# A change to a kernel

A Trainium2 kernel in raw Bass. Each change is traced through the code before it is run; then its result is given, and at the end why.

## The inputs

From the reference program:

~~~python
D_MODEL = 1024
BATCH = 1
SEQ = 256
DEPTH = 1
CHUNK = 64
POOL_GROUPS = 4
POOL_WINDOWS = (2, 4, 8, 16)
POOL_WIDTH = D_MODEL // 2
POOL_GROUP_DIM = POOL_WIDTH // POOL_GROUPS
SB_HEAD_DIM = 64
SB_HEADS = D_MODEL // 128
SB_WIDTH = SB_HEADS * SB_HEAD_DIM
SB_BLOCK = 128
MEM_LEN = 256
X_HEADS = 4
X_HEAD_DIM = D_MODEL // 16
X_WIDTH = X_HEADS * X_HEAD_DIM
N_BRANCHES = 3
D_FF = -(-8 * D_MODEL // (3 * 256)) * 256
RMS_EPS = 1e-6
IN_WIDTH = POOL_WIDTH + 3 * SB_WIDTH + X_WIDTH + N_BRANCHES * D_MODEL
HEAD_DIM = 64
MOBA_HEADS = 8
MOBA_BLOCK = 256
MOBA_TOPK = 3
DSA_HEADS = 8
DSA_MAX_TOPK = 256
IDX_HEADS = 8
IDX_DIM = 64
N_GROUPS = 4
EXPERTS_PER_GROUP = 8
N_EXPERTS = N_GROUPS * EXPERTS_PER_GROUP
EXPERT_TOPK = 2
EXPERT_FF = 512
DISPATCH_BLOCK = 256
Q_CHUNK = 128
ROPE_THETA = 10000.0
NEG = -1e30
MOBA_WIDTH = MOBA_HEADS * HEAD_DIM
DSA_WIDTH = DSA_HEADS * HEAD_DIM
IDX_SCALE = (IDX_HEADS * IDX_DIM) ** -0.5
IN_COLS = sum(IN_SIZES)
def setup_inputs(seed=0):
    out = dict(first_inputs(seed))
    for name, value in second_inputs(seed + 1).items():
        if name != "x":
            out[name + "_2"] = value
    return out
def setup_inputs(seed=0):
    import zlib
    import numpy as np
    out = dict(_drawn_inputs(seed))
    spreads = {}
    factors = {'pool_scale': 2.792,
     'norm_mem': 6.942,
     'norm_ffn_post': 3.063,
     'g_mix_2': 4.26,
     'g_ffn_2': 4.033,
     'b_group_2': 8.0,
     'b_expert_2': 16.01,
     'g_final_2': 8.093}
    for name, (base, spread) in spreads.items():
        noise = np.random.default_rng([zlib.crc32(name.encode()), seed]).standard_normal(out[name].shape)
        drawn = base * np.exp(spread * noise) if base else spread * noise
        out[name] = __import__('jax').numpy.asarray(drawn.astype(out[name].dtype))
    for name, factor in factors.items():
        out[name] = (out[name] * factor).astype(out[name].dtype)
    return out
~~~

## The kernel

This version passes the check below. Parts that the changes do not touch are left out, as marked.

~~~python
import numpy as np
import concourse.bass as bass
from concourse import mybir
F32 = mybir.dt.float32
F32R = mybir.dt.float32r
I32 = mybir.dt.int32
ACT = mybir.ActivationFunctionType
ALU = mybir.AluOpType
AX = mybir.AxisListType
P = 128
T = 256
TB = T // P
D = 1024
KC = D // P
# ... lines 15 to 18 left out
UNIT = 2048
UC = 256
# ... lines 21 to 29 left out
QUAD = 4
# ... lines 31 to 41 left out
    def put(name, value):
        a, b = TABLE[name]
        t[:, a:b] = value
# ... lines 45 to 77 left out
def unit_plan(a):
    units = []
    def add(name, w, c0, kc=KC, cols=UC, k0=0, **more):
        src = w[k0 * P:(k0 + kc) * P, c0:c0 + cols].rearrange("(c p) n -> p c n", p=P)
        units.append(dict(name=name, src=[(0, cols, src)], kc=kc, cols=cols, **more))
    kv, w_in = a["w_mem_kv"][0], a["w_in"][0]
    def add_wide(name, w, c0, p=0, **more):
        for j in range(2):
            add(name, w, c0, kc=KC // 2, cols=2 * UC, k0=KC // 2 * j, form="W", j=j, p=p, **more)
# ... lines 87 to 106 left out
        units.append(dict(name="down", src=[(0, D, src)], kc=2, cols=D, form="F", i=i))
# ... lines 108 to 115 left out
    units.append(dict(name="kiwi", kc=KC, cols=136, form="K",
                      src=[(0, DH, src[:, :, 3584:3584 + DH]), (DH, 136, src[:, :, 3584:3656])]))
    for name, c0, f in (("qi", 3072, "B"), ("kb", 2048, "B"), ("qb", 1536, "B"), ("vb", 2560, "W"),
# ... lines 119 to 122 left out
        for j in range(2):
            add(name, w2, c0 + UC * j, form=f, j=j)
    for p in range(4):
        add_wide("gate2", w2, 3656 + 2 * UC * p, p)
    for b, (w, o0) in enumerate((("w_proj_a_2", 0), ("w_proj_b_2", 4))):
# ... lines 128 to 134 stand in the diff
BY_VECTOR = ("merge", "u", "out", "out2", "q", "k", "xq")
BY_HALF = ()
FFN_BANKS = {"g": (0,), "u": (1,)}
def step_plan(units):
# ... lines 139 to 141 left out
    plan = []
# ... lines 143 to 190 left out
    for u in range(first["kiwi"], first["gate2"]):
# ... lines 192 to 195 left out
        if waiting:
            plan.append(("rope", *waiting.pop()))
        if units[u]["name"] in ROPED:
            waiting.append((ropes, u))
# ... lines 200 to 224 left out
    plan.append(("finish", 0))
    unit(b23)
    pieces(18, 19)
    plan += [("finish", 1), ("finish", 2)]
    unit(first["out2"])
# ... lines 230 to 237 stand in the diff
    plan = step_plan(units)
    U = len(units)
    G0 = next(u for u, x in enumerate(units) if x["name"] == "g")
    NF = FF // UC
    base = -(-nc.sbuf_base // 64) * 64
    at = base
    def put(name, shape, dt):
        nonlocal at
        t = nc.alloc_sbuf_tensor_at(name, shape, dt, offset=at)
        at += -(-4 * int(np.prod(shape[1:])) // 32) * 32
        return t
# ... lines 249 to 261 left out
    o_lo = put("o_lo", [P, 10, T], F32R)
    o_end = at
    h_at = at
    h = put("h", [P, TB, D], F32)
    gain_rows = [put(f"gain_row{i}", [P, D], F32) for i in range(2)]
# ... lines 267 to 273 stand in the diff
    minus_half = put("minus_half", [P, TB], F32)
    w_route = put("w_route", [P, KC, 36], F32)
    b_route = put("b_route", [P, 36], F32)
    softmax = put("softmax", [P, 16], F32)
    index_w = put("index_w", [P, TB, 8], F32)
# ... lines 279 to 284 left out
    ident = const("ident")
# ... lines 286 to 288 left out
    def temp(name, shape, dt=F32, at_=None):
        nonlocal where
        if at_ is None:
            at_ = where
            where += 4 * int(np.prod(shape[1:]))
            assert where <= temp_end, name
        return nc.alloc_sbuf_tensor_at(name, shape, dt, offset=at_)
# ... lines 296 to 305 left out
    gates_at = where
    gates = temp("gates", [P, 24, T])
    win = temp("win", [P, 4, CAUSAL], at_=arena_at)
    pool_w_sb = temp("pool_w_sb", [P, 4, P])
    mixed = temp("mixed", [P, 4, T], at_=gates_at + 16384 + 1024)
    x_f = temp("x_f", [P, KC, T], at_=gates_at)
    rstd_row = temp("rstd_row", [P, T], at_=arena_at + 6144)
# ... lines 313 to 319 stand in the diff
    where = heads_end
    kb, qb = (temp(n, [P, 4, T]) for n in ("kb", "qb"))
    vb = temp("vb", [P, TB, 512])
    ki = temp("ki", [P, T])
    score = temp("score", [P, CAUSAL])
# ... lines 325 to 335 left out
    n3 = nc.alloc_sbuf_tensor_at("n3", [P, TB, D], F32, offset=o_at)
    assert TABLE["sin"][1] - TABLE["later"][0] == TB * D
    n3g = nc.alloc_sbuf_tensor_at("n3g", [P, TB, KC, P], F32, offset=tab_at + 4 * TABLE["later"][0])
    n3T = nc.alloc_sbuf_tensor_at("n3T", [P, KC, T], F32, offset=o_at + 8192)
# ... lines 340 to 350 left out
    y_quad = moe("y_quad", [P, D], where=o_at + 16384)
# ... lines 352 to 365 left out
    gate_T = moe("gate_T", [P, QUAD, T], where=o_at + 16384)
    y_part = moe("y_part", [P, 2, UC])
    xg = moe("xg", [P, KC, P])
# ... lines 369 to 371 left out
    ps = nc.alloc_psum_tensor("ps", [P, 8, 512], F32)
    bank_of, banks_of, bank_before = {}, {}, {}
    turn, last_in = 0, {}
    for u, x in enumerate(units):
# ... lines 376 to 378 left out
        if x["name"] in BY_HALF or x["name"] == "merge":
            banks = (0, 1)
        elif x["name"] in ("g", "u"):
            banks = FFN_BANKS[x["name"]]
        elif x["form"] == "W":
            banks = x.get("banks", (turn % 2, (turn + 1) % 2))
# ... lines 385 to 388 left out
        for i, bank in enumerate(banks):
# ... lines 390 to 401 left out
    fourth_w = [extra_w1[:, :, :], extra_w3[:, :, :], even_w[2]]
    third_w = [t[:, :, :].rearrange("p s (c n) -> p (s c) n", c=b // 2) for t, b in zip(third, (KC, KC, 4))]
    def sem(name):
        return nc.alloc_semaphore(name)
# ... lines 406 to 413 left out
    in_mem, in_rows, in_ident, in_table, in_win, in_mix = (
        sem(f"in_{n}") for n in ("mem", "rows", "ident", "table", "windows", "mix"))
    in_x = [sem("in_x0"), sem("in_x1")]
    in_gain = [sem("in_gain0"), sem("in_gain1")]
    sq_ready, y_half, sq_half = sem("sq_part_ready"), sem("ffn_y_half"), sem("ffn_sq_half")
# ... lines 419 to 429 left out
    hg_ready, route_T, route_out = sem("hg_ready"), sem("route_T"), sem("route_out")
    vec_T = sem("vec_T")
# ... lines 432 to 434 left out
        sem(n) for n in ("z_done", "prep_done", "exp_done", "mid_ready", "mid_done", "expo_ready", "a_done",
                         "right_ready", "o_done", "pair_out"))
# ... lines 437 to 447 left out
    in_fourth = [sem(f"fourth_w{n}_in") for n in (1, 3, 2)]
# ... lines 449 to 451 left out
    hot_ready, xg_done, xg_ready, gt_done, gt_ready = (sem(n) for n in ("hot_ready", "xg_done", "xg_ready",
                                                                        "gt_done", "gt_ready"))
    e_w1 = sem("e_w1")
# ... lines 455 to 461 stand in the diff
    fin_ready = [sem("final_ready0"), sem("final_ready1")]
# ... lines 463 to 467 left out
    def wait_out(eng, u, half=1):
        if units[u]["name"] == "merge":
            eng.wait_ge(piece_out, piece_at[u] + len(units[u]["js"]) - 1 + half)
        elif units[u]["form"] == "W":
            eng.wait_ge(tok_out, 2 * wide_pair[u] + half + 1)
        elif units[u]["name"] in BY_VECTOR:
            eng.wait_ge(out_dve, outs(u, True))
        else:
            eng.wait_ge(out_act, outs(u, False))
# ... lines 477 to 490 left out
    def piece_ended(eng, m):
        u = piece_list[m][0]
        if m + 1 < len(piece_list) and piece_list[m + 1][0] == u:
            eng.wait_ge(piece_done, m + 1 - sum(v < u for v in piece_at))
# ... lines 495 to 501 stand in the diff
    def half_of(g, j):
        return g[:, 2 * j:2 * j + 2, :].rearrange("p a b -> p (a b)")
    def chunks_of(x, j):
        return x[:, 4 * (j // 2):4 * (j // 2) + 4, P * (j % 2):P * (j % 2) + P]
    def in_chunks(bank):
        return ps[:, bank, :].rearrange("p (a b) -> p a b", a=4)
# ... lines 508 to 516 left out
    def _(sp):
        def load(u):
            if u >= 3:
                sp.wait_ge(lo_ready, u - 2)
            kc, cols = units[u]["kc"], units[u]["cols"]
# ... lines 522 to 524 left out
        for tb in range(TB):
            sp.dma_start(h[:, tb, :], a["x"][0, P * tb:P * tb + P, :]).then_inc(in_x[tb], 16)
        for u in range(2):
            dst = ring[:, u, :].rearrange("p (c n) -> p c n", c=KC // 2)
            for half, landing in enumerate((half_in[u], landed[u])):
                part = slice(2 * half, 2 * half + 2)
                sp.dma_start(dst[:, part, :], units[u]["src"][0][2][:, part, :]).then_inc(landing, 16)
# ... lines 532 to 554 left out
        def expert_load(e, places, which, landing):
            src = sources[which][:, bass.ds(e, 1), :, :].rearrange("p e c n -> p (e c) n")
            sp.dma_start(places[which], src).then_inc(landing, 16)
        def half_load(which, half):
            n = (KC, KC, 4)[which] // 2
            part = slice(n * half, n * half + n)
            landing = (first_half, landed_w[0])[half][which]
            sp.dma_start(even_w[which][:, part, :], sources[which][:, 0, part, :]).then_inc(landing, 16)
# ... lines 563 to 576 left out
        sp.wait_ge(lo_ready, U - 2)
        expert_load(1, odd_w, 1, landed_w[1][1])
        sp.wait_ge(unit_done, U - 2)
        expert_load(2, third_w, 0, in_third3[0])
        sp.wait_ge(lo_ready, U)
        expert_load(1, odd_w, 2, landed_w[1][2])
        sp.wait_ge(unit_done, U - 1)
# ... lines 584 to 595 stand in the diff
        expert_load(4, even_w, 1, landed_w[0][1])
        sp.wait_ge(e_y, 1)
        expert_load(3, fourth_w, 2, in_fourth[2])
# ... lines 599 to 625 left out
        for tb in range(TB):
            sp.wait_ge(fin_ready[tb], 1)
            sp.dma_start(out[0, P * tb:P * tb + P, :], n3[:, tb, :]).then_inc(fin_out, 16)
        sp.wait_ge(fin_out, 32)
    @block.gpsimd
    def _(pool):
        nc.gpsimd.memset(minus_half[:, :], -0.5).then_inc(half_ready, 1)
        pool.wait_ge(half_ready, 1)
        def row_load(i, v):
            pool.dma_start(gain_rows[i][:, :], v.partition_broadcast(P)).then_inc(in_gain[i], 16)
# ... lines 636 to 652 left out
        def add_branch(g, b, j, ended, m):
            total = g[:, 2 * j:2 * j + 2, :].rearrange("p a b -> p (a b)")
            part = g[:, 8 * b + 2 * j:8 * b + 2 * j + 2, :].rearrange("p a b -> p (a b)")
            pool.wait_ge(piece_out, m + 1)
            nc.gpsimd.tensor_tensor(total, total, part, ALU.add).then_inc(ended, 1)
# ... lines 658 to 684 left out
    def _(pe):
        mm = nc.tensor.matmul
# ... lines 687 to 690 left out
        def unit(u):
            x = units[u]
            kc, cols, s = x["kc"], x["cols"], u % 3
# ... lines 694 to 710 left out
        def wide_unit(u, hi, lo):
# ... lines 712 to 714 left out
            for k in range(TB * 4):
                tb, c = (k % TB, k // TB) if u == 0 else (k // 4, k % 4)
                if j == 0 and c == 0 and bank_before[u][tb] is not None:
                    wait_out(pe, *bank_before[u][tb])
                if units[u]["name"] in ("out", "out2") and units[u]["p"] == 0 and c == 0:
# ... lines 720 to 725 stand in the diff
                tok = slice(P * tb, P * tb + P)
                last = three(ps[:, banks_of[u][tb], :], x_hi[:, 4 * j + c, tok], x_lo[:, 4 * j + c, tok],
# ... lines 728 to 731 left out
        def merge_unit(u, hi, lo):
            x, m0 = units[u], piece_at[u]
            kc, o = x["kc"], x["o0"]
            for i in range(len(x["js"])):
# ... lines 736 to 740 left out
                col = slice(2 * UC * (i // 2), 2 * UC * (i // 2) + 2 * UC)
                tok = slice(P * (i % 2), P * (i % 2) + P)
                for c in range(kc):
# ... lines 744 to 749 stand in the diff
                last = nc.tensor.transpose(ps[:, 2 + j, P * i:P * i + P],
                                           half_of((gates, gates2)[layer], j)[:, P * i:P * i + P], ident)
            last.then_inc(sum_T, 1)
        def dense(x, bank, hi, lo, part_ready=None):
            kc, cols = x["kc"], x["cols"]
# ... lines 755 to 826 left out
        def norm(n):
            if n == 0:
# ... lines 829 to 832 left out
                nc.tensor.transpose(ps[:, 7, 0:8], rows[0:8, :], ident[0:8, 0:8]).then_inc(vec_T, 1)
                for tb in range(TB):
                    pe.wait_ge(in_x[tb], 16)
                    for g in range(4):
                        for c in (2 * g, 2 * g + 1):
                            last = nc.tensor.transpose(
                                ps[:, 2 + g, T * (c % 2) + P * tb:T * (c % 2) + P * tb + P],
                                h[:, tb, P * c:P * c + P], ident)
                        if tb == 1:
                            last.then_inc(norm_T, 1)
# ... lines 843 to 851 stand in the diff
            q, kk, v, p0 = head_in(k)
            if k >= lo + 2:
# ... lines 854 to 900 left out
        def route_logits(r):
            pe.wait_ge(route_out, r + 1)
            if r == 0:
                pe.wait_ge(in_route, 64)
            half, tb = divmod(r, 2)
            for c in range(4 * half, 4 * half + 4):
                last = mm(ps[:, 6 + tb, 0:36], n3T[:, c, P * tb:P * tb + P], w_route[:, c, :], start=c == 0,
                          stop=c == KC - 1)
            if r == 3:
                last.then_inc(logit_done, 1)
        for step, *arg in plan:
# ... lines 912 to 933 left out
            elif step == "unit":
                u = arg[0]
                if units[u]["name"] == "merge":
                    if units[u]["b"] == 0:
                        pe.wait_ge(*((pool_out, 1) if u < G0 else (pair_out, 10)))
# ... lines 939 to 944 stand in the diff
                pe.wait_ge(f_ready, 1)
                for g in range(4):
                    dst = ps[:, 6, T * g:T * g + T] if g < 2 else ps[:, 7, T * (g - 2):T * (g - 2) + T]
                    col = slice(P * g, P * g + P)
                    mm(dst, p_tok[:, 0, col], win[:, g, 0:T], start=True, stop=False)
# ... lines 950 to 991 left out
            elif step == "index":
                pe.wait_ge(rope_done, 3)
                for i in (arg[0], arg[0] + 1):
                    p0 = DH * (i % 2)
                    q, kk, bank = qi[p0:p0 + DH, i // 2, :], ki[p0:p0 + DH, :], 4 + i % 2
                    if i >= 2:
# ... lines 998 to 1013 stand in the diff
            elif step == "finish":
                if arg[0] < 3:
                    turn_sum(arg[0], u // second_merge)
            elif step in ("piece", "topk", "select", "sigmoid"):
# ... lines 1018 to 1029 stand in the diff
        mm(ps[:, 4, EXPERTS:2 * EXPERTS], ones[:, :], chosen[:, 0, :], start=False, stop=True).then_inc(rank_done, 1)
        mm(ps[:, 7, 0:EXPERTS], ones[:, :], chosen[:, 0, :], start=True, stop=False)
        mm(ps[:, 7, 0:EXPERTS], ones[:, :], chosen[:, 1, :], start=False, stop=True).then_inc(count_done, 1)
        def quad_body(q):
            looped = not isinstance(q, int)
# ... lines 1035 to 1044 left out
            last.then_inc(xg_done, 1)
# ... lines 1046 to 1064 left out
            def add_to_tokens(e):
                if e == 0:
                    pe.wait_ge(gt_ready, q + 1)
                    pe.wait_ge(gt_rest, q + 1)
# ... lines 1069 to 1078 stand in the diff
            for e in range(QUAD):
                places, landing, arrived = place_of(e)
                done = pe.snap(e0 + e) if looped else e0 + e
                for n in range(2):
                    if not looped and q == 0 and e == 0:
                        pe.wait_ge(first_half[n], 16)
                    pe.wait_ge(landing[n], arrived)
                    for c in range(KC):
                        if e == 0 and n == 0 and c % 4 == 0:
                            pe.wait_ge((xg_part, xg_ready)[c // 4], q + 1)
# ... lines 1089 to 1115 left out
    def _(act):
        chain = [0]
        fn = nc.scalar.activation
        def link(ins):
            chain[0] += 1
            ins.then_inc(act_chain, 1)
            act.wait_ge(act_chain, chain[0])
        nc.scalar.add_instruction(mybir.InstLoadActFuncSet(act_func_set_id=EXP_AND_LN, ins=[], outs=[],
                                                           name=nc.get_next_instruction_name()))
# ... lines 1125 to 1131 stand in the diff
        next_split = [0]
        def split(u):
            while next_split[0] <= min(u, U - 1):
                split_one(next_split[0])
                next_split[0] += 1
        def split_one(u):
# ... lines 1138 to 1142 left out
            fn(w_hi[:, u % 3, 0:n], ring[:, u % 3, 0:n], ACT.Copy).then_inc(hi_ready, 1)
        def split_ffn(i, j):
# ... lines 1145 to 1150 left out
            fn(w_hi[:, s, :], ring[:, s, :], ACT.Copy).then_inc(hi_ready, 1)
        tokens = {"p": p_tok, "v": v1, "vb": vb, "va": va}
        def evacuate(u):
# ... lines 1154 to 1169 left out
            if name == "mk":
                fn(mk[:, 2 * j:2 * j + 2, :].rearrange("p a b -> p (a b)"), full, ACT.Copy).then_inc(out_act, 1)
# ... lines 1172 to 1174 left out
            elif name == "kiwi":
                act.wait_ge(sq_done, 4)
                link(fn(score_b[0][0:8, 0:T], full[0:8, T:2 * T], ACT.Copy, scale=512.0 ** -0.5))
                fn(prob_b[0][:, 0:T], full[:, 0:T], ACT.Copy).then_inc(out_act, 1)
            elif name in ROPED:
# ... lines 1180 to 1182 left out
                fn(prob_b[r % 2][:, :], full, ACT.Copy).then_inc(out_act, 1)
            else:
                raise ValueError(name)
        def squares(event, src, ready, junk=junk):
            for tb in range(TB):
                ready(tb)
                ins = fn(junk[:, :], src[:, tb, :], ACT.Square, accum_out=stat[:, event, tb:tb + 1])
                link(ins) if tb == 0 else ins.then_inc(sq_done, 1)
        def first_hi(g):
            act.wait_ge(norm_T, g + 1)
            for c in (2 * g, 2 * g + 1):
                ins = fn(x_hi[:, c, :], ps[:, 2 + g, T * (c % 2):T * (c % 2) + T], ACT.Copy, scale=vec[:, c:c + 1])
            ins.then_inc(xh_ready, 1)
        def split_half(u, half):
            part = slice(UNIT // 2 * half, UNIT // 2 * half + UNIT // 2)
            act.wait_ge((half_in[u], landed[u])[half], 16)
            fn(w_hi[:, u, part], ring[:, u, part], ACT.Copy).then_inc((hi_half, hi_ready)[half], 1)
        def memory_hi(g):
            act.wait_ge(f_ready, g + 1)
            fn(o_hi[:, 2 * g:2 * g + 2, :].rearrange("p a b -> p (a b)"),
               x_f[:, 2 * g:2 * g + 2, :].rearrange("p a b -> p (a b)"), ACT.Copy).then_inc(xh_ready, 1)
# ... lines 1204 to 1207 left out
        def scores(k):
            s = k % 2
            if kind(k) == "sb":
# ... lines 1211 to 1215 left out
                fn(score_b[s][:, 0:CAUSAL], score_b[s][:, 0:CAUSAL], ACT.Ln, bias=1.0).then_inc(exp_done, 1)
            else:
# ... lines 1218 to 1221 left out
                for tb in range(TB):
                    ins = fn(prob_b[s][:, c[tb]:c[tb + 1]], src[:, c[tb]:c[tb + 1]], ACT.Exp,
                             bias=softmax[:, 8 * s + tb:8 * s + tb + 1], scale=scale,
                             accum_out=softmax[:, 8 * s + 2 + tb:8 * s + 3 + tb])
                    link(ins) if tb == 0 else ins.then_inc(exp_done, 1)
        def middle(k):
            if k >= 12:
                act.wait_ge(mid_done, k + 1)
                fn(right_b[k % 2][:, 0:CAUSAL], ps[:, (6, 2)[k % 2], 0:CAUSAL], ACT.Copy).then_inc(right_ready, 1)
            if kind(k) == "sb":
                act.wait_ge(expo_ready, k + 1)
                fn(right_b[k % 2][:, 0:CAUSAL], expo_b[k % 2][:, 0:CAUSAL], ACT.Exp).then_inc(a_done, 1)
        used = 0
        for step, *arg in plan:
# ... lines 1236 to 1252 left out
            elif step == "residual":
# ... lines 1254 to 1266 left out
                for g in range(4):
                    act.wait_ge(norm_T, 4 * n + g + 1)
                    for c in (2 * g, 2 * g + 1):
                        ins = fn(x_hi[:, c, :], ps[:, 2 + g, T * (c % 2):T * (c % 2) + T], ACT.Copy,
                                 scale=vec[:, gain_at[n] + c:gain_at[n] + c + 1])
                    ins.then_inc(xh_ready, 1)
# ... lines 1273 to 1275 left out
            elif step == "unit":
# ... lines 1277 to 1281 left out
                if units[u]["name"] == "out":
                    half = units[u]["p"]
                    for tb in range(TB if units[u]["j"] else 0):
                        act.wait_ge(*((unit_done, u + 1) if tb else (tok_half, wide_pair[u] + 1)))
# ... lines 1286 to 1302 stand in the diff
                for b, j in arg[1]:
                    part = g[:, 8 * b + 2 * j:8 * b + 2 * j + 2, :].rearrange("p a b -> p (a b)")
                    fn(part, part, ACT.Sigmoid).then_inc(sig_ready, 1)
            elif step == "finish":
                j = arg[0]
                act.wait_ge(sum_T, (0 if used <= G0 else 4) + j + 1)
                fn(chunks_of(x_hi, j), in_chunks(2 + j), ACT.Copy).then_inc(sum_hi, 1)
            elif step == "row":
                pass
            elif step == "pool_window":
                act.wait_ge(pool_w, 1)
                for b in range(2):
                    ins = fn(mixed[:, 2 * b:2 * b + 2, :].rearrange("p a b -> p (a b)"), ps[:, 6 + b, :], ACT.Copy)
                    link(ins) if b == 0 else ins.then_inc(pool_mixed, 1)
# ... lines 1317 to 1321 left out
            elif step == "index":
                for i in (arg[0], arg[0] + 1):
# ... lines 1324 to 1326 left out
                    fn(score_b[i % 2][:, 0:CAUSAL], ps[:, 4 + i % 2, 0:CAUSAL], ACT.Relu).then_inc(ix_relu, 1)
            elif step == "ffn":
                def gate(i):
                    act.wait_ge(gate_out, i + 1)
                    fn(silu_g[:, :], silu_g[:, :], ACT.Silu).then_inc(out_act, 1)
# ... lines 1332 to 1342 left out
                used = G0 + 3 * NF
        act.wait_ge(root_done, mean_turn[moe_event])
# ... lines 1345 to 1354 stand in the diff
        def quad_body(q):
            e0 = act.snap(q * QUAD) if not isinstance(q, int) else 0
            act.wait_ge(xg_half, q + 1)
            fn(xg[:, 0:4, :].rearrange("p a b -> p (a b)"), ps[:, 4, :], ACT.Copy).then_inc(xg_part, 1)
            for e in range(QUAD):
                act.wait_ge(e_up, e0 + (e + 1))
                fn(silu_e[:, :], ps[:, 6, 0:P], ACT.Silu).then_inc(e_silu, 1)
                if e == 0:
                    act.wait_ge(gt_done, q + 1)
                    fn(gate_T[:, 0:2, :].rearrange("p a b -> p (a b)"), ps[:, 4, :], ACT.Copy).then_inc(gt_ready, 1)
                act.wait_ge(e_y, e0 + (e + 1))
                fn(y_part[:, e % 2, :], ps[:, 7, 0:UC], ACT.Copy).then_inc(e_yA, 1)
# ... lines 1367 to 1371 left out
        act.wait_ge(comb_done, n_pass * EXPERTS)
        for i in range(2):
# ... lines 1374 to 1381 stand in the diff
        fn(n3[:, 0, :], n3[:, 0, :], ACT.Copy, scale=stat[:, last_event, 6:7]).then_inc(fin_ready[0], 1)
    @block.vector
    def _(dve):
        chain = [0]
        v = nc.vector
        def link(ins):
            chain[0] += 1
            ins.then_inc(dve_chain, 1)
            dve.wait_ge(dve_chain, chain[0])
# ... lines 1391 to 1408 left out
        def flat(x):
            return x.rearrange("p a b -> p (a b)")
# ... lines 1411 to 1417 left out
        def take_row(n):
            dve.wait_ge(row_done, n + 1)
            ins = v.tensor_copy((first_row if n == 0 else rstd_row)[:, :], ps[:, 6 if n < 2 else 2, 0:T])
            if n == 0:
                ins.then_inc(first_kept, 1)
# ... lines 1423 to 1425 left out
            else:
                ins.then_inc(row_kept, 1)
                dve.wait_ge(row_kept, 1)
        def first_low(g):
            dve.wait_ge(xh_ready, g + 1)
            for c in (2 * g, 2 * g + 1):
                ins = v.scalar_tensor_tensor(x_lo[:, c, :], ps[:, 2 + g, T * (c % 2):T * (c % 2) + T], vec[:, c:c + 1],
                                             x_hi[:, c, :].bitcast(F32), ALU.mult, ALU.subtract)
            ins.then_inc(x_ready, 1)
        def split_half(u, half):
            part = slice(UNIT // 2 * half, UNIT // 2 * half + UNIT // 2)
# ... lines 1437 to 1439 left out
        def memory_full(g):
            dve.wait_ge(norm_T, 4 + g + 1)
            for c in (2 * g, 2 * g + 1):
                ins = v.scalar_tensor_tensor(x_f[:, c, :], ps[:, 2 + g, T * (c % 2):T * (c % 2) + T],
                                             vec[:, gain_at[1] + c:gain_at[1] + c + 1], rstd_row[:, :], ALU.mult,
                                             ALU.mult)
                link(ins) if c % 2 == 0 else ins.then_inc(f_ready, 1)
# ... lines 1447 to 1506 left out
        columns = ((0, P), (P, CAUSAL))
# ... lines 1508 to 1538 left out
        def weights(k):
# ... lines 1540 to 1546 left out
            else:
                cut = (0, T, 2 * T) if kd == "x" else (0, P, CAUSAL)
                link(v.reciprocal(softmax[:, 8 * s + 6:8 * s + 8], softmax[:, 8 * s + 2:8 * s + 4]))
                for tb in range(TB):
                    part = prob_b[s][:, cut[tb]:cut[tb + 1]]
                    ins = v.tensor_scalar(part, part, softmax[:, 8 * s + 6 + tb:8 * s + 7 + tb], None, ALU.mult)
                    link(ins) if tb == 0 else ins.then_inc(mid_ready, 1)
        def keep_past(k):
            if kind(k) == "sb":
                dve.wait_ge(a_done, k + 1)
                right = right_b[k % 2][:, 0:CAUSAL]
                v.tensor_tensor(right, right, const("keep"), ALU.mult).then_inc(right_ready, 1)
        def piece(m):
# ... lines 1560 to 1562 left out
            part, total = (flat(g[:, n + 2 * j:n + 2 * j + 2, :]) for n in (8 * b, 0))
            piece_ended(dve, m)
            v.tensor_tensor(part, part, ps[:, m % 2, :], ALU.mult).then_inc(piece_out, 1)
            if b == 1 and j >= 2:
# ... lines 1567 to 1569 left out
                v.tensor_tensor(total, total, part, ALU.add).then_inc(dve_sum, 1)
# ... lines 1571 to 1585 left out
        def ffn():
            def gate(i, done):
# ... lines 1588 to 1590 left out
                v.tensor_tensor(halves(silu_g[:, :]), halves(ps[:, 0, :]), row_twice, ALU.mult).then_inc(gate_out, 1)
            def up(i, done):
                dve.wait_ge(unit_done, done)
                v.tensor_tensor(halves(act_f[:, :]), halves(ps[:, 1, :]), row_twice, ALU.mult).then_inc(out_dve, 1)
                dve.wait_ge(out_dve, i + (outs(G0 - 1, True) + 1))
                dve.wait_ge(out_act, i + (outs(G0 - 1, False) + 1))
                v.tensor_tensor(act_f[:, :], act_f[:, :], silu_g[:, :], ALU.mult).then_inc(up_out, 1)
# ... lines 1598 to 1619 left out
            gate(0, G0 + 1)
            split(G0 + 3)
# ... lines 1622 to 1627 stand in the diff
        for step, *arg in plan:
            if step == "norm" and arg[0] == 0:
                dve.wait_ge(vec_T, 1)
                v.tensor_copy(vec[:, 0:8], ps[:, 7, 0:8]).then_inc(vec_ready, 1)
# ... lines 1632 to 1640 left out
                mean_square(norm_event[0])
            elif step == "memory":
# ... lines 1643 to 1649 stand in the diff
                    if g == 0:
                        take_row(1)
# ... lines 1652 to 1669 left out
            elif step == "unit":
# ... lines 1671 to 1683 left out
                if units[u]["name"] == "out" and units[u]["j"]:
# ... lines 1685 to 1687 left out
                    cols = slice(512 * half, 512 * half + 512)
# ... lines 1689 to 1697 left out
                elif units[u]["name"] == "out2" and units[u]["j"]:
# ... lines 1699 to 1701 left out
                    cols = slice(512 * half, 512 * half + 512)
                    for tb in range(TB):
                        dve.wait_ge(*((unit_done, u + 1) if tb else (tok_half, wide_pair[u] + 1)))
                        part = h[:, tb, cols]
# ... lines 1706 to 1711 stand in the diff
                for g in range(4):
                    src = ps[:, 6 + g // 2, T * (g % 2):T * (g % 2) + T]
                    gain = vec[:, 16 + g:17 + g]
                    link(v.tensor_scalar(o_hi[:, g, :], src, gain, None, ALU.mult))
                    ins = v.scalar_tensor_tensor(o_lo[:, g, :], src, gain, o_hi[:, g, :].bitcast(F32), ALU.mult,
                                                 ALU.subtract)
                    link(ins) if g < 3 else ins.then_inc(pool_out, 1)
            elif step == "heads":
                if max(sum(arg, [])) < 12:
# ... lines 1721 to 1723 left out
                    for part, ks in ((take_middle, arg[1]), (take_pair, arg[2]), (keep_past, arg[1]),
                                     (weights, arg[0])):
                        for k in ks:
                            part(k)
                else:
                    for part, ks in ((take_pair, arg[2]), (maxima, arg[0]), (weights, arg[0])):
                        for k in ks:
                            part(k)
# ... lines 1732 to 1741 stand in the diff
                for i in (arg[0], arg[0] + 1):
                    dve.wait_ge(ix_relu, i + 1)
                    for tb, (c0, c1) in enumerate(columns):
                        w, src = index_w[:, tb, i:i + 1], score_b[i % 2][:, c0:c1]
                        if i == 0:
                            ins = v.tensor_scalar(score[:, c0:c1], src, w, None, ALU.mult)
                        else:
                            ins = v.scalar_tensor_tensor(score[:, c0:c1], src, w, score[:, c0:c1], ALU.mult, ALU.add)
                        link(ins) if tb == 0 else ins.then_inc(ix_acc, 1)
# ... lines 1751 to 1760 left out
        dve.wait_ge(hg_ready, 4)
# ... lines 1762 to 1764 left out
        dve.wait_ge(sq_ready, 4)
# ... lines 1766 to 1768 left out
        for tb in range(TB):
# ... lines 1770 to 1787 left out
        for tb in range(TB):
            link(v.max(best8[:, tb, :], masked_e[:, tb, 0:EXPERTS]))
        link(v.tensor_copy(top2[:, :, 0:2], best8[:, :, 0:2]))
        for tb in range(TB):
# ... lines 1792 to 1820 left out
        def quad_body(q, i, again=None):
            looped = not isinstance(q, int)
# ... lines 1823 to 1827 left out
            for tb in range(TB):
                mine = rank[:, tb, bass.ds(at_e, QUAD)].unsqueeze(2).to_broadcast([P, QUAD, SLOTS])
                hot = one_hot[:, tb, :].rearrange("p (e s) -> p e s", e=QUAD)
# ... lines 1831 to 1846 stand in the diff
                v.tensor_tensor(hid[:, :].rearrange("p (b i) -> p i b", b=4),
                                silu_e[:, :].rearrange("p (i b) -> p i b", b=4),
                                ps[:, 6, P:2 * P].rearrange("p (i b) -> p i b", b=4), ALU.mult)\
# ... lines 1850 to 1852 left out
                if e == 0:
                    dve.wait_ge(gt_done, q + 1)
                    v.tensor_copy(flat(gate_T[:, 2:4, :]), ps[:, 5, :]).then_inc(gt_rest, 1)
# ... lines 1856 to 1867 left out
        for i in (1, 0):
            if i == 0:
# ... lines 1870 to 1878 stand in the diff
        link(v.tensor_reduce(stat[:, last_event, 0:2], sq_part[:, :, 0:2], AX.X, ALU.add))
        mean_square(last_event)
        dve.wait_ge(root_done, mean_turn[last_event])
        v.tensor_scalar(n3[:, 1, :], n3[:, 1, :], stat[:, last_event, 7:8], None, ALU.mult).then_inc(fin_ready[1], 1)
# ... lines 1883 to 1903 left out
~~~

## The check

Each version is built for the chip and then run in the instruction-level simulator with its race detector on. The run must end, and the outputs must be finite and agree with the reference within bounds. A version can fail by a data race, a semaphore race, a deadlock, NaN or inf, wrong values, a read of memory that it has not written, or a refusal by the build. The simulator fills memory that was never written with NaN and refuses most reads of bytes that still belong to an earlier tile.

## Change 1, to the kernel above

~~~diff
--- before.py
+++ after.py
@@ -128,7 +128,7 @@
         for j in (0, 2):
             add("merge", a[w][0], UC * j, kc=4, cols=2 * UC, form="M", js=range(j, j + 2), b=b, o0=o0)
     for p in range(2):
-        add_wide("out2", a["w_out_2"][0], 2 * UC * p, p, banks=(0, 1))
+        add_wide("out2", a["w_out_2"][0], 2 * UC * p, p, banks=(2 * p, 2 * p + 1))
     return units
 ROPED = ("kiwi", "qi", "kb", "qb", "ka", "qa")
 EXP_AND_LN = 6
@@ -230,8 +230,6 @@
     plan.append(("finish", 3))
     for j in range(1, 4):
         unit(first["out2"] + j)
-        plan.append(("route", j - 1))
-    plan.append(("route", 3))
     return plan
 def layers_kernel(nc, a, table, windows, out):
     units = unit_plan(a)
@@ -267,7 +265,7 @@
     assert at - h_at == 16384
     tab_at = at
     tab = put("tab", [P, TABLE_W], F32)
-    vec = put("vec", [P, 36], F32)
+    vec = put("vec", [P, 44], F32)
     ones = put("ones", [P, P], F32)
     stat = put("stat", [P, 8, 8], F32)
     sq_part = put("sq_part", [P, TB, 4], F32)
@@ -313,7 +311,7 @@
     first_row = temp("first_row", [P, T], at_=arena_at + 7168)
     junk = temp("junk", [P, D], at_=temp_at)
     mem_tok = temp("mem_tok", [P, TB, D], at_=gates_at + 8192)
-    rows = temp("rows", [36, P], at_=gates_at + 16384 + 5120)
+    rows = temp("rows", [44, P], at_=gates_at + 16384 + 5120)
     y_tok = temp("y_tok", [P, TB, D], at_=gates_at + 8192)
     silu_g = temp("silu_g", [P, 2 * T], at_=heads_end)
     act_f = temp("act_f", [P, 2 * T], at_=heads_end + 2048)
@@ -455,7 +453,7 @@
     e_up, e_silu, e_hid, e_hidT, e_y, e_yA = (sem(n) for n in (
         "e_up", "e_silu", "e_hid", "e_hidT", "e_y", "e_y_act"))
     gt_rest, xg_half = sem("gt_rest"), sem("xg_half")
-    bank_open, seeded = sem("residual_banks_open"), sem("residual_seeded")
+    seeded = sem("residual_seeded")
     sq_low, gain_high, sq_all = sem("final_sq_low"), sem("final_gain_high"), sem("final_sq_all")
     comb_done = sem("comb_done")
     fin_gain, fin_out = sem("final_gain"), sem("final_out")
@@ -495,7 +493,7 @@
         else:
             eng.wait_ge(unit_done, u + 1)
     N_ROPE = len(rope_of)
-    gain_at = (0, 8, 20, 28)
+    gain_at, route_gain = (0, 8, 20, 28), 36
     norm_event, post_event, moe_event, last_event = (0, 1, 3, 5), (2, 4), 6, 7
     out0, out20 = first["out"], first["out2"]
     mean_turn = {event: n + 1 for n, event in enumerate((0, 1, 3, 5, 6, 7))}
@@ -584,12 +582,14 @@
         expert_load(2, third_w, 1, in_third3[1])
         sp.wait_ge(unit_done, U)
         expert_load(2, third_w, 2, in_third3[2])
+        sp.wait_ge(route_T, 4)
+        sp.wait_ge(sq_ready, 4)
+        sp.wait_ge(seeded, 4)
+        sp.wait_ge(hg_ready, 4)
+        expert_load(3, fourth_w, 1, in_fourth[1])
         sp.wait_ge(logit_done, 1)
         sp.wait_ge(n3_ready, 2)
         expert_load(3, fourth_w, 0, in_fourth[0])
-        sp.wait_ge(seeded, 4)
-        sp.wait_ge(sq_ready, 4)
-        expert_load(3, fourth_w, 1, in_fourth[1])
         sp.wait_ge(e_w1, 1)
         expert_load(4, even_w, 0, landed_w[0][0])
         sp.wait_ge(e_up, 1)
@@ -720,6 +720,12 @@
                     if j == 0 and tb == 1:
                         turn_sum(3, u // out20)
                     pe.wait_ge(merged_ready, 4 * (u // out20) + 2 * j + tb + 1)
+                if units[u]["name"] == "out2" and c == 2:
+                    half = units[u]["p"]
+                    if (j, tb) == (1, 1):
+                        turn_residual(2 * half)
+                    elif (half, j, tb) == (1, 0, 0):
+                        turn_residual(1)
                 if u < 2 and tb == 0 and c % 2 == 0:
                     pe.wait_ge(*((lo_ready, u + 1) if c else (lo_half, u + 1)))
                     pe.wait_ge(x_ready, 2 * u + c // 2 + 1)
@@ -744,6 +750,15 @@
                     last = three(ps[:, m % 2, :], o_hi[:, o + c, tok], o_lo[:, o + c, tok], hi[:, c, col],
                                  lo[:, c, col], c == 0, c == kc - 1)
                 last.then_inc(piece_done if i + 1 < len(x["js"]) else unit_done, 1)
+        def turn_residual(r):
+            half, tb = divmod(r, 2)
+            wait_out(pe, out20 + 2 * half + 1, tb)
+            if r >= 2:
+                pe.wait_ge(route_out, r - 1)
+            for i in range(4):
+                c = 4 * half + i
+                last = nc.tensor.transpose(ps[:, 4 + r % 2, P * i:P * i + P], h[:, tb, P * c:P * c + P], ident)
+            last.then_inc(route_T, 1)
         def turn_sum(j, layer):
             pe.wait_ge((pool_sum, dve_sum)[j // 2], 2 * layer + j % 2 + 1)
             for i in range(4):
@@ -843,9 +858,9 @@
                 keep_warm(8, 0)
             else:
                 pe.wait_ge(in_mem, 16)
-                pe.wait_ge(in_rows, 64)
+                pe.wait_ge(in_rows, 80)
                 pe.wait_ge(vec_ready, 1)
-                nc.tensor.transpose(ps[:, 7, 0:36], rows[:, :], ident[0:36, 0:36]).then_inc(vec_T, 1)
+                nc.tensor.transpose(ps[:, 7, 0:44], rows[:, :], ident[0:44, 0:44]).then_inc(vec_T, 1)
                 for g in range(4):
                     turn_over(mem_tok, g)
         def scores(k, lo):
@@ -939,6 +954,9 @@
                     else:
                         pe.wait_ge(pair_out, 6 if u < G0 else 14)
                 unit(u)
+                if u == out20 + 2:
+                    route_logits(0)
+                    route_logits(1)
             elif step == "pool_window":
                 wait_out(pe, first["p"] + 1)
                 pe.wait_ge(in_win, 16)
@@ -998,16 +1016,6 @@
                         pe.wait_ge(ix_relu, i - 1)
                     mm(ps[:, bank, 0:P], q[:, 0:P], kk[:, 0:P], start=True, stop=True)
                     mm(ps[:, bank, P:CAUSAL], q[:, P:T], kk, start=True, stop=True).then_inc(ix_z, 1)
-            elif step == "route":
-                r = arg[0]
-                if r:
-                    route_logits(r - 1)
-                half, tb = divmod(r, 2)
-                pe.wait_ge(hg_ready, r + 1)
-                for i in range(4):
-                    c = 4 * half + i
-                    last = nc.tensor.transpose(ps[:, 2 + r, P * i:P * i + P], n3[:, tb, P * c:P * c + P], ident)
-                last.then_inc(route_T, 1)
             elif step == "memory":
                 if arg[0] == 0:
                     row(1)
@@ -1018,12 +1026,9 @@
                 pass
             else:
                 raise ValueError(step)
+        route_logits(2)
+        turn_residual(3)
         route_logits(3)
-        wait_out(pe, U - 1)
-        for g in range(4):
-            last = mm(ps[:, g, :].rearrange("p (a b) -> p a b", a=4), ones[:, :],
-                      ident.unsqueeze(1).to_broadcast([P, 4, P]), start=True, stop=True)
-        last.then_inc(bank_open, 1)
         pe.wait_ge(route_sel, 1)
         mm(ps[:, 4, 0:2 * EXPERTS], const("before"), chosen[:, :, :].rearrange("p b e -> p (b e)"), start=True,
            stop=False)
@@ -1069,10 +1074,11 @@
                     if not looped and q == 0:
                         pe.wait_ge(seeded, 4)
                 pe.wait_ge(e_yA, pe.snap(e0 + (e + 1)) if looped else e0 + e + 1)
-                for tb in range(TB):
+                for turn in range(TB):
                     for g in range(4):
+                        tb, at_g = (turn + g) % TB, UC * (g % 2)
                         part = slice(SLOTS * g, SLOTS * g + SLOTS)
-                        last = mm(ps[:, g, T * tb:T * tb + T], gate_T[part, e, P * tb:P * tb + P],
+                        last = mm(ps[:, 2 * (g // 2) + tb, at_g:at_g + UC], gate_T[part, e, P * tb:P * tb + P],
                                   y_part[part, e % 2, :], start=False, stop=True, tile_position=(SLOTS * g, 0),
                                   skip_group_check=True)
                 last.then_inc(comb_done, 1)
@@ -1125,7 +1131,7 @@
         act.dma_start(rows[0:8, :], a["norm_mix_pre"][0].rearrange("(r n) -> r n", n=P)).then_inc(in_pre, 16)
         act.dma_start(ident, table[:, 0:P]).then_inc(in_ident, 16)
         r = 8
-        for name, n in (("norm_mem", 8), ("pool_scale", 4), ("norm_ffn_pre", 8), ("g_mix_2", 8)):
+        for name, n in (("norm_mem", 8), ("pool_scale", 4), ("norm_ffn_pre", 8), ("g_mix_2", 8), ("g_ffn_2", 8)):
             act.dma_start(rows[r:r + n, :], a[name][0].rearrange("(r n) -> r n", n=P)).then_inc(in_rows, 16)
             r += n
         act.dma_start(pool_w_sb[:, :, :], a["w_pool_mix"][0].rearrange("g c d -> c g d")).then_inc(in_mix, 16)
@@ -1286,17 +1292,19 @@
                         fn(junk[:, 0:512], ps[:, banks_of[u][tb], :], ACT.Square, accum_out=sq_part[:, tb, half:half + 1])\
                             .then_inc(sq_tok[tb], 1)
                         act.wait_ge(sq_tok[tb], half + 1)
+                elif units[u]["name"] == "out2":
+                    half = units[u]["p"]
+                    for tb in range(TB if units[u]["j"] else 0):
+                        part = h[:, tb, 512 * half:512 * half + 512]
+                        wait_out(act, u, tb)
+                        fn(y_quad[:, 0:512], part, ACT.Square, accum_out=sq_part[:, tb, half:half + 1])\
+                            .then_inc(sq_ready, 1)
+                        fn(ps[:, banks_of[u][tb], :], part, ACT.Copy).then_inc(seeded, 1)
+                        act.wait_ge(sq_ready, 2 * half + tb + 1)
                 elif units[u]["name"] not in BY_VECTOR:
                     evacuate(u)
                 if (u + 3 < G0 or u >= G0 + 3 * NF) and not ending:
                     split(u + 3)
-            elif step == "route":
-                r = arg[0]
-                half, tb = divmod(r, 2)
-                act.wait_ge(hg_ready, r + 1)
-                fn(y_quad[:, 0:512], h[:, tb, 512 * half:512 * half + 512], ACT.Square,
-                   accum_out=sq_part[:, tb, half:half + 1]).then_inc(sq_ready, 1)
-                act.wait_ge(sq_ready, r + 1)
             elif step == "sigmoid":
                 wait_out(act, (first["merge"], second_merge)[arg[0]] - 1)
                 g = (gates, gates2)[arg[0]]
@@ -1345,10 +1353,6 @@
         for tb in range(TB):
             fn(n3g[:, tb, :, :], n3[:, tb, :].rearrange("t (p c) -> t c p", c=KC), ACT.Copy,
                scale=stat[:, moe_event, 6 + tb:7 + tb]).then_inc(n3_ready, 1)
-        act.wait_ge(bank_open, 1)
-        for g in range(4):
-            fn(ps[:, g, :].rearrange("p (a b) -> p a b", a=TB), h[:, :, UC * g:UC * g + UC], ACT.Copy)\
-                .then_inc(seeded, 1)
         act.wait_ge(route_in, 1)
         fn(exp_out[:, :, :].rearrange("p a b -> p (a b)"), exp_in[:, :, :].rearrange("p a b -> p (a b)"), ACT.Exp)\
             .then_inc(route_exp, 1)
@@ -1374,8 +1378,8 @@
             if i:
                 act.wait_ge(gain_high, 1)
             for tb in range(TB):
-                ins = fn(y_quad[:, 512 * i:512 * i + 512].rearrange("p (a b) -> p a b", a=2),
-                         ps[:, 2 * i:2 * i + 2, T * tb:T * tb + T], ACT.Square, accum_out=sq_part[:, tb, i:i + 1])
+                ins = fn(y_quad[:, 512 * i:512 * i + 512], ps[:, 2 * i + tb, :], ACT.Square,
+                         accum_out=sq_part[:, tb, i:i + 1])
                 link(ins) if tb == 0 else ins.then_inc((sq_low, sq_all)[i], 1)
         act.wait_ge(root_done, mean_turn[last_event])
         act.wait_ge(fin_gain, 1)
@@ -1622,6 +1626,11 @@
             up(0, G0 + 2)
             parts(0)
             ffn_loop(dve, triple)
+        def take_turned(r):
+            at_r = route_gain + 4 * (r // 2)
+            dve.wait_ge(route_T, r + 1)
+            v.tensor_tensor(chunks_of(n3T, r), in_chunks(4 + r % 2),
+                            vec[:, at_r:at_r + 4].unsqueeze(2).to_broadcast([P, 4, P]), ALU.mult).then_inc(route_out, 1)
         v.memset(ones[:, :], 1.0).then_inc(ones_ready, 1)
         dve.wait_ge(ones_ready, 1)
         used = 0
@@ -1643,7 +1652,7 @@
                 g = arg[0]
                 if g < 0:
                     dve.wait_ge(vec_T, 2)
-                    link(v.tensor_copy(vec[:, 8:36], ps[:, 7, 8:36]))
+                    link(v.tensor_copy(vec[:, 8:44], ps[:, 7, 8:44]))
                     dve.wait_ge(sq_done, 2)
                     mean_square(norm_event[1])
                 else:
@@ -1706,6 +1715,10 @@
                         v.tensor_tensor(part, part, ps[:, banks_of[u][tb], :], ALU.add).then_inc(tok_out, 1)
                         wait_out(dve, u, tb)
                         v.tensor_tensor(n3[:, tb, cols], part, gain_rows[0][:, cols], ALU.mult).then_inc(hg_ready, 1)
+                        if half or tb == 0:
+                            take_turned(2 * half + tb)
+                elif u == out20 + 2:
+                    take_turned(1)
             elif step == "pool_mix":
                 dve.wait_ge(in_table, 16)
                 dve.wait_ge(pool_p, 1)
@@ -1732,10 +1745,6 @@
             elif step == "ffn":
                 ffn()
                 used = G0 + 3 * NF
-            elif step == "route":
-                r = arg[0]
-                dve.wait_ge(route_T, r + 1)
-                v.tensor_copy(chunks_of(n3T, r), in_chunks(2 + r)).then_inc(route_out, 1)
             elif step == "rope":
                 rope(*arg)
             elif step == "index":
@@ -1831,16 +1840,19 @@
                 v.tensor_tensor(hot, slots, mine, ALU.is_equal).then_inc(hot_part, 1)
                 dve.wait_ge(hot_part, q * 2 + (tb + 1))
             if not looped:
+                dve.wait_ge(xg_done, 1)
+                v.tensor_copy(flat(xg[:, 4:8, :]), ps[:, 5, :]).then_inc(xg_ready, 1)
                 gate_weights()
             for tb in range(TB):
                 hot = one_hot[:, tb, :].rearrange("p (e s) -> p e s", e=QUAD)
                 gate = gate_e[:, tb, bass.ds(at_e, QUAD)].unsqueeze(2).to_broadcast([P, QUAD, SLOTS])
                 ins = v.tensor_tensor(gated_hot[:, tb, :].rearrange("p (e s) -> p e s", e=QUAD), hot, gate, ALU.mult)
             ins.then_inc(hot_ready, 1)
-            if not looped:
+            if looped:
+                dve.wait_ge(xg_done, q + 1)
+                v.tensor_copy(flat(xg[:, 4:8, :]), ps[:, 5, :]).then_inc(xg_ready, 1)
+            else:
                 count_passes()
-            dve.wait_ge(xg_done, q + 1)
-            v.tensor_copy(flat(xg[:, 4:8, :]), ps[:, 5, :]).then_inc(xg_ready, 1)
             for e in range(QUAD):
                 done = dve.snap(e0 + (e + 1)) if looped else e + 1
                 dve.wait_ge(e_silu, done)
@@ -1870,9 +1882,7 @@
                 dve.wait_ge(sq_low, 1)
             cols = slice(512 * i, 512 * i + 512)
             for tb in range(TB):
-                ins = v.tensor_tensor(n3[:, tb, cols].rearrange("p (a b) -> p a b", a=2),
-                                      ps[:, 2 * i:2 * i + 2, T * tb:T * tb + T],
-                                      gain_rows[1][:, cols].rearrange("p (a b) -> p a b", a=2), ALU.mult)
+                ins = v.tensor_tensor(n3[:, tb, cols], ps[:, 2 * i + tb, :], gain_rows[1][:, cols], ALU.mult)
             ins.then_inc((fin_gain, gain_high)[i], 1)
         dve.wait_ge(sq_all, 1)
         dve.wait_ge(fin_gain, 1)
~~~

### Trace

1. Hunks in order.
- `out2` banks become (0,1) for p=0 and (2,3) for p=1.
- The `route` plan steps go.
- `vec` and `rows` grow from 36 to 44; `in_rows` goes from 64 to 80; a fifth row DMA loads `g_ffn_2`; `route_gain` = 36.
- `bank_open` goes. `seeded` is now raised by ACT inside the `out2` units.
- SP loads `fourth_w[1]` before `fourth_w[0]`, behind `route_T`, `sq_ready`, `seeded` and `hg_ready`, each at 4.
- PE gains `turn_residual` (banks 4, 5), called inside `wide_unit`. `route_logits` calls move, and the ones-by-ident matmuls on banks 0-3 go.
- The combine writes bank `2*(g//2)+tb` at column `256*(g%2)`.
- ACT squares and seeds per unit. DVE gains `take_turned`.
- The first quad's `xg` copy moves before `gate_weights`. The final reads use bank `2*i+tb`.

2. Rows. The DMA offsets are 8 (8 rows), 16 (4), 20 (8), 28 (8), 36 (8), ending at 44. They match `gain_at` = (0, 8, 20, 28) and `route_gain` = 36. Five DMAs of 16 give 80, the count PE waits for. The transpose is [44,128] against `ident[0:44, 0:44]` into bank 7 columns 0:44, and DVE copies 8:44. Rounded to 32 bytes, `vec` goes from 160 to 192 bytes per partition, a growth of 32. The total cannot be formed from the printed lines.

3. Accumulator banks. The units are out20 (p0,j0), +1 (p0,j1), +2 (p1,j0) and +3 (p1,j1). Do banks 2 and 3 still hold `turn_sum` 0 and 1 when +2 starts? With p=0 and c=0, PE waited for `merged_ready` 4+2j+tb+1, which is 5, 6, 7 and 8. The value 8 is met in unit +1 at tb=1, before +2. Lines that raise `merged_ready` are left out; the out matmuls read `x_lo` behind it, so it follows the reads of banks 2-5.

4. `turn_residual(0)`: unit +1, tb=1, c=2, hence after the wait for 8. It waits for `tok_out` of tb 0. DVE gets there from `tok_half`, which belongs to the tb 0 half of this unit, so PE need not finish tb 1. It writes bank 4 and `route_T` becomes 1. DVE's `take_turned(0)` then reads bank 4 and `route_out` becomes 1. DVE goes on to tb=1, waits for the unit's `unit_done`, and takes no turn since half=0 and tb=1. No cycle.

5. `turn_residual(1)`: unit +2, tb=0, c=2, waiting for `tok_out` of tb 1. DVE raises it in step +1 after the unit ends, without needing +2. Bank 5 held `turn_sum(3)`, covered by the 8. DVE takes it in its step +2 at `route_T` 2. PE then calls `route_logits(0)` and `(1)`, needing `route_out` 1 and 2; both are reachable.

6. `turn_residual(2)`: unit +3, tb=1, c=2, waiting for tb 0's `tok_out` and `route_out` 1, so bank 4 has been read. DVE takes it inside tb=0 of +3. After the units, `route_logits(2)` waits for 3. `turn_residual(3)` waits for tb 1's `tok_out` and `route_out` 2, so bank 5 is free. `route_logits(3)` waits for 4. The later rank matmuls in bank 4 follow `route_out` 3.

7. Could splits starve PE while DVE or ACT waits? ACT's `split(u+2)` in step +1 reaches U-1, before its new waits there. DVE's split lines in the unit step are left out.

8. Values. `take_turned(r)` multiplies chunks 4*half..+3 by `vec[:, 36+4*half ...]`. Column 36+c of `vec` is features 128c to 128c+127 and the transposed slice is `P*c:P*c+P`. Gain times transposed h equals the transpose of h times gain, which is what `n3` carried if `gain_rows[0]` holds `g_ffn_2`; its load is in left-out lines. Only one input is PSUM. The output covers `n3T` chunks 4*(r//2)..+3 and token half r%2, one quarter each.

9. Seeding. ACT's `wait_out(act, u, tb)` follows DVE's add, the bank's last reader. Bank 0 is seeded while PE writes banks 1, 4 and then 2; bank 1 is seeded after +1 ends; banks 2 and 3 after their own adds. Each seed is `h[:, tb, 512*half...]` in bank 2*half+tb. Are the written-bits set without the removed matmuls? The Trainium skill's PSUM page says that engine writes leave the bits alone and that an accumulating matmul adds where the bit is set. The `out2` matmuls write `ps[:, banks_of[u][tb], :]`, all 512 columns and 128 partitions, after which no printed matmul restarts banks 0-3. The bits stay set and the seed is kept.

10. `y_quad` is at o_at+16384, and `o_hi` and `o_lo` take 10240 bytes each, ending at 20480. Their merge readers precede `out2` on PE, whose matmuls complete in order. Squares wait for `sq_ready` 1, 2, 3, 4 before the next use of `y_quad`. The total of 4 matches DVE and SP.

11. `h` may be overwritten by `fourth_w[1]`. Readers are PE transposes (`route_T` 4), ACT squares (`sq_ready` 4), seeds (`seeded` 4) and DVE's gain product (`hg_ready` 4). SP waits for all four. None depends on an SP load issued after them. The address of `extra_w3` is left out; the old `seeded` and `sq_ready` waits fit `h`.

12. Combine. Turn 0: g0→bank 0 col 0, g1→bank 1 col 256, g2→bank 2 col 0, g3→bank 3 col 256. Turn 1: g0→bank 1 col 0, g1→bank 0 col 256, g2→bank 3 col 0, g3→bank 2 col 256. Every (tb, g) occurs once. The final read of bank 2*i+tb, all 512 columns, is features 512i onward for token block tb. Values agree.

13. Row tiles: g is row tile 32g, and each bank now takes two. The skill's PSUM page warns that different row tiles must not write one bank at the same time. Within a turn the banks are distinct. Across turns, g1 of turn 0 (bank 1) and g0 of turn 1 (bank 1) are three issues apart with no semaphore. Concurrent tiles start about 4 ns apart, so g0's second matmul could begin while g1's first is finishing. This is a real hardware exposure. Within PE, though, matmuls start and complete in program order and the bytes are disjoint. Whether the check models this overlap is not shown.

14. First quad on DVE: `xg_done` is now waited before `hot_ready` is raised. Does PE's gather need `hot_ready`? `hot_ready` follows `gated_hot`, which serves `gate_T`, while the gather needs `one_hot`, signalled by `hot_part` at 2. PE's waits are in left-out lines, so this cannot be closed. Looped passes keep the old order. Bank 5's `gate_T` part is read later at `gt_done`.

15. Final tail: `sq_low` still keeps DVE's reads of banks 0 and 1 behind ACT's squares, and squares and gain products read full banks after `comb_done`.

16. Weighing. No printed line gives a certain fault. The riskiest new access is the seed into banks 0-3 without fresh matmuls; `wait_out(act, u, tb)` and the full-bank `out2` accumulation close it. Remaining risks are the row-tile sharing of step 13 (B) and the unseen gather wait of step 14 (D). A pass is the likelier forecast.

Verdict before the run: it passes the check (chance of passing: 69 in 100).

### Result

The version failed with a data race.

~~~text
PsumBankConflict: PSUM bank conflict (core 0): PE WRITE(ps) and the earlier PE WRITE(ps) both use PSUM bank 1, partitions 0-31, and nothing orders them: the earlier instruction is PE instruction #3869 and engine PE is only synchronized with PE instructions through #3803. PSUM collision: two Tensor Engine matmuls from different row tiles (stationary operands at SBUF partitions 32 and 0, tiling mode 32x128) write the same PSUM bank quadrant (partitions 0-127 and 0-127) without ordering. The PE array runs different row tiles of one tiling mode concurrently; on trn2 this is NRT error 1004 (PSUM_COLLISION) at 4 or more fp32 columns per matmul and silently wrong sums at 1-2 columns.
Prior Instruction I-3979 :  PE Matmult out=[dt.float32@ps_set+768:[[4096, 128], [1, 256]]] in=[dt.float32@y_part_133_set+16384:[[512, 32], [1, 256]], dt.float32@gate_T_132_set+32896:[[1024, 32], [1, 128]]] start_tensor_calc=False stop_tensor_calc=True tile_size=(32, 128) tile_position=(32, 0) 
Current Instruction I-3982 :  PE Matmult out=[dt.float32@ps_set+512:[[4096, 128], [1, 256]]] in=[dt.float32@y_part_133_set:[[512, 32], [1, 256]], dt.float32@gate_T_132_set+128:[[1024, 32], [1, 128]]] start_tensor_calc=False stop_tensor_calc=True tile_size=(32, 128) tile_position=(0, 0) 
~~~

## Trying a fix

Step 13 found it. I-3979 is g1 of turn 0 (row tile 32, ps+768: bank 1, column 256); I-3982 is g0 of turn 1 (row tile 0, ps+512). The repair returns each row tile to its own bank g, with seeds and final reads matching.

~~~diff
--- before.py
+++ after.py
@@ -1075,9 +1075,8 @@
                         pe.wait_ge(seeded, 4)
                 pe.wait_ge(e_yA, pe.snap(e0 + (e + 1)) if looped else e0 + e + 1)
-                for turn in range(TB):
+                for tb in range(TB):
                     for g in range(4):
-                        tb, at_g = (turn + g) % TB, UC * (g % 2)
                         part = slice(SLOTS * g, SLOTS * g + SLOTS)
-                        last = mm(ps[:, 2 * (g // 2) + tb, at_g:at_g + UC], gate_T[part, e, P * tb:P * tb + P],
+                        last = mm(ps[:, g, T * tb:T * tb + T], gate_T[part, e, P * tb:P * tb + P],
                                   y_part[part, e % 2, :], start=False, stop=True, tile_position=(SLOTS * g, 0),
                                   skip_group_check=True)
@@ -1300,6 +1299,9 @@
                         fn(y_quad[:, 0:512], part, ACT.Square, accum_out=sq_part[:, tb, half:half + 1])\
                             .then_inc(sq_ready, 1)
-                        fn(ps[:, banks_of[u][tb], :], part, ACT.Copy).then_inc(seeded, 1)
                         act.wait_ge(sq_ready, 2 * half + tb + 1)
+                    for tb in range(TB if units[u]["j"] else 0):
+                        fn(ps[:, 2 * half:2 * half + 2, T * tb:T * tb + T],
+                           h[:, tb, 512 * half:512 * half + 512].rearrange("p (a b) -> p a b", a=2), ACT.Copy)\
+                            .then_inc(seeded, 1)
                 elif units[u]["name"] not in BY_VECTOR:
                     evacuate(u)
@@ -1379,6 +1381,6 @@
                 act.wait_ge(gain_high, 1)
             for tb in range(TB):
-                ins = fn(y_quad[:, 512 * i:512 * i + 512], ps[:, 2 * i + tb, :], ACT.Square,
-                         accum_out=sq_part[:, tb, i:i + 1])
+                ins = fn(y_quad[:, 512 * i:512 * i + 512].rearrange("p (a b) -> p a b", a=2),
+                         ps[:, 2 * i:2 * i + 2, T * tb:T * tb + T], ACT.Square, accum_out=sq_part[:, tb, i:i + 1])
                 link(ins) if tb == 0 else ins.then_inc((sq_low, sq_all)[i], 1)
         act.wait_ge(root_done, mean_turn[last_event])
@@ -1883,5 +1885,7 @@
             cols = slice(512 * i, 512 * i + 512)
             for tb in range(TB):
-                ins = v.tensor_tensor(n3[:, tb, cols], ps[:, 2 * i + tb, :], gain_rows[1][:, cols], ALU.mult)
+                ins = v.tensor_tensor(n3[:, tb, cols].rearrange("p (a b) -> p a b", a=2),
+                                      ps[:, 2 * i:2 * i + 2, T * tb:T * tb + T],
+                                      gain_rows[1][:, cols].rearrange("p (a b) -> p a b", a=2), ALU.mult)
             ins.then_inc((fin_gain, gain_high)[i], 1)
         dve.wait_ge(sq_all, 1)
~~~

Bank g receives only row tile 32g, so no two row tiles share a bank. Each seed now spans both banks of its half, and both seeds come after ACT has waited for both DVE adds; PE then writes other banks. seeded still reaches 4, and no out2 step waits for it. No space or semaphore is added. The remaining risk is a later fault in values or in the expert loop that this message hid; a pass is likely. Chance of passing: 84 in 100.

The patched version passed the check.

The pass confirms the diagnosis: with one row tile per bank the race is gone, and seeds, combine and final reads agree in layout. It cures the fault and adds no wait to the combine. It gives up the seed of token block 0 before block 1's add, and the whole-bank final reads. No hunk was tested alone, and the patched version was not run on a chip. Keeping the new layout would instead need a completion wait or an explicit drain wherever a bank passes from one row tile to another; that was not tried.

## Why change 1 failed

The deciding rule is on the Trainium skill's PSUM page: different row tiles may not write one bank at the same time, and software must synchronise them. Disjoint columns do not help. Before the change, `ps[:, g, T * tb:T * tb + T]` kept one row tile per bank. A chip is exposed too: the page measured error 1004 for such writes at 4 or more fp32 columns per matmul, and these have 256. This kernel was not run on one.

The trace in hindsight. Step 13 found the exact pair and the page's warning, then let it go: "Within PE, though, matmuls start and complete in program order and the bytes are disjoint." Neither keeps the writes apart. Different row tiles run at once, so g0's second matmul can start while g1's first is still writing, and the hazard goes by bank × quadrant, whatever the bytes. Step 16 then demoted the finding to a remaining risk. Its "No printed line gives a certain fault" is false, since the combine loop is printed in full, and its "riskiest new access", the seed, was not the fault.

Step 10 says `o_hi` and `o_lo` end at 20480. `put("o_lo", [P, 10, T], F32R)` is 10240 bytes, but `o_hi`'s shape and the placing of `o_at` are not printed, so that figure was assumed.

Step 9's claim that the bits stay set is supported: the patched version also seeds banks 0-3 without the removed matmuls. Step 14's open question is settled as well: the patched version keeps the new order of `xg_done` and `hot_ready`, and it ran to the end.

To carry over. When a change alters which PSUM bank each `tile_position` row tile writes, list the row tiles per bank over all turns; two different ones of one tiling mode that write the same 32-partition quadrant of a bank with no completion wait or explicit drain between them can collide, even with disjoint columns and in-order issue.
